# A change to a kernel

A Trainium2 kernel in raw Bass for eight cores. Each change is traced through the code before it is run; then its result is given, and at the end why.

## The inputs

From the reference program:

~~~python
D_MODEL = 2048
BATCH = 8
SEQ = 2048
DEPTH = 1
CHUNK = 64
SUB_CHUNK = 16
N_SUB = CHUNK // SUB_CHUNK
A_HEADS = 8
A_HEAD_DIM = 128
A_WIDTH = A_HEADS * A_HEAD_DIM
B_HEADS = 4
B_KEY_DIM = 128
B_VAL_DIM = 256
B_KEY_WIDTH = B_HEADS * B_KEY_DIM
B_VAL_WIDTH = B_HEADS * B_VAL_DIM
GK_RANK = 16
GATE_LOGIT_NORMALIZER = 16.0
IN_WIDTH = 4 * A_WIDTH + 2 * B_KEY_WIDTH + 2 * B_VAL_WIDTH + GK_RANK + 2 * D_MODEL
FFN_HIDDEN = -(-(8 * D_MODEL) // (3 * 256)) * 256
N_MOD = 6
EPS = 1e-6
kernel_name = "hgrn2_gla_parallel_hybrid_adaln"
def setup_inputs(seed: int = 0) -> dict:
    key = jax.random.key(seed)
    ks = jax.random.split(key, 20)
    D, L = D_MODEL, DEPTH
    def nrm(k, shape, s):
        return jax.random.normal(k, shape, jnp.float32) * s
    return {
        "x": nrm(ks[0], (BATCH, SEQ, D), 1.0),
        "c": nrm(ks[1], (BATCH, D), 1.0),
        "w_ada": nrm(ks[2], (L, D, N_MOD * D), 0.5 * D ** -0.5),
        "b_ada": nrm(ks[3], (L, N_MOD * D), 0.01),
        "norm1_w": 1.0 + nrm(ks[4], (L, D), 0.02),
        "w_in": nrm(ks[5], (L, D, IN_WIDTH), D ** -0.5),
        "w_gk2": nrm(ks[6], (L, GK_RANK, B_KEY_WIDTH), GK_RANK ** -0.5),
        "b_gk2": nrm(ks[7], (L, B_KEY_WIDTH), 0.01),
        "lb_param": nrm(ks[8], (L + 1, A_WIDTH), 0.5),
        "a_norm_w": 1.0 + nrm(ks[9], (L, A_HEAD_DIM), 0.02),
        "b_norm_w": 1.0 + nrm(ks[10], (L, B_VAL_DIM), 0.02),
        "w_up_a": nrm(ks[11], (L, A_WIDTH, D), A_WIDTH ** -0.5),
        "w_up_b": nrm(ks[12], (L, B_VAL_WIDTH, D), B_VAL_WIDTH ** -0.5),
        "w_o": nrm(ks[13], (L, D, D), D ** -0.5),
        "norm2_w": 1.0 + nrm(ks[14], (L, D), 0.02),
        "w_ffn_in": nrm(ks[15], (L, D, 2 * FFN_HIDDEN), D ** -0.5),
        "w_ffn_out": nrm(ks[16], (L, FFN_HIDDEN, D), FFN_HIDDEN ** -0.5),
        "final_norm_w": 1.0 + nrm(ks[17], (D,), 0.02),
    }
~~~

## The kernel

This version passes the check below. Parts that the changes do not touch are left out, as marked.

~~~python
import numpy as np
import concourse.bass as bass
import concourse.mybir as mybir
from concourse.bass_utils import run_bass_kernel_spmd
from contextlib import ExitStack
F32 = mybir.dt.float32
BF16 = mybir.dt.bfloat16
AF = mybir.ActivationFunctionType
ALU = mybir.AluOpType
D = 2048
T = 2048
ST = 1024
NST = T // ST
EPS = 1e-6
KB = 1024
NSLOT = 10
SM_BADA = 0
SM_N1 = 96
SM_N2 = 112
SM_NF = 128
SM_LB0 = 144
SM_LB1 = 152
SM_ANW = 160
SM_BNW = 161
SM_BGK = 163
SM_CT = 167
NSM = 183
HEADS = [('B', 0), ('A', 0), ('A', 1), ('B', 1), ('A', 2), ('A', 3), ('B', 2), ('A', 4), ('A', 5), ('B', 3), ('A', 6), ('A', 7)]
NSTEP = {'A': 8, 'B': 12, 'C': 8}
TAIL = {
    'A': [['T1'], ['A0', 'KV0'], ['A1'], ['O00', 'KV1'], ['N0'], ['O10'], ['N1'], []],
    'B': [['A0', 'KV0'], ['A1'], ['O00'], ['O01', 'KV1'], ['N0'], ['O10'], ['O11'], ['N1']],
# ... lines 33 to 40 stand in the diff
        mine = steps.setdefault(at, [])
        for _ in range(parts):
            if n % 4 == 0 and n > 0:
                mine.append(('turn', blk + n // 4 - 1))
            mine.append(('part', blk + n // 4, n % 4))
# ... lines 46 to 57 stand in the diff
class Count:
    def __init__(self, h, name):
        self.h = h
        self.name = name
        self.n = 0
        self.marks = {}
    def up(self, key=None, by=1):
        self.n += by
        if key is not None:
            self.marks[key] = self.n
        return by
    def at(self, key):
        return self.marks.get(key, 1) if Count.counting else self.marks[key]
    counting = False
class Uses:
    def __init__(self):
        self.n = 0
        self.at = {}
class NoIns:
    def then_inc(self, sem, by=1):
        return self
class NoEngine:
    def wait_ge(self, sem, value):
        return None
    def matmul(self, *a, **k):
        return NoIns()
    def transpose(self, *a, **k):
        return NoIns()
    def activation(self, *a, **k):
        return NoIns()
    def tensor_tensor(self, *a, **k):
        return NoIns()
    def tensor_scalar(self, *a, **k):
        return NoIns()
    def scalar_tensor_tensor(self, *a, **k):
        return NoIns()
    def tensor_copy(self, *a, **k):
        return NoIns()
# ... lines 96 to 101 left out
def build_nc():
# ... lines 103 to 120 left out
    with es:
        R1b = es.enter_context(nc.sbuf_tensor("R1", [128, 64 * KB // 4], F32))
        R23b = es.enter_context(nc.sbuf_tensor("R23", [128, 94 * KB // 4], F32))
        WRb = es.enter_context(nc.sbuf_tensor("WR", [128, NSLOT * 4 * KB // 4], F32))
        CSb = es.enter_context(nc.sbuf_tensor("CS", [128, 21 * KB // 4], F32))
        PBb = es.enter_context(nc.psum_tensor("PB", [128, 4096], F32))
        def mem(base, off, n, dt, parts=128):
            size = n * (2 if dt == BF16 else 4)
            ap = base[0:parts, off // 4:(off + size) // 4]
# ... lines 130 to 212 left out
        class SevenLong:
            def __init__(self, kh, keeps):
# ... lines 215 to 219 left out
                def place(n, k):
                    at = n * kh + k
                    return mem(WRb, FEW * 4096 + at * 1024, 512, BF16) if at < 16 else r23(56 * KB + (at - 16) * 1024, 512, BF16)
# ... lines 223 to 228 left out
                def temp(n):
                    return lambda k, m: (mem(WRb, FEW * 4096 + (n * kh + k) * 1024, m * 512, BF16) if n * kh + k < 16
# ... lines 231 to 296 left out
        product7 = sem("part_product_done")
# ... lines 298 to 300 left out
        every = [product7, act_seven, dve_seven, dve_sum, *full_pd, *free_pd, *full.values(), *free.values(), pe_sq, pe_ada, act_small, act_sq, act_norm, act_h,
                 act_front, act_tail, dve_small, dve_mod, dve_x, dve_h, dve_front, dve_state, dve_y, dve_mg, dve_res, dve_out]
        wsem = [es.enter_context(nc.semaphore(f"weights_landed_{i}")) for i in range(NSLOT)]
# ... lines 304 to 309 left out
        class Ring(Uses):
            def clear(self):
                self.size = NSLOT
                self.next = 0
                self.turn = [0] * NSLOT
                self.user = [None] * NSLOT
            def take(self, key):
                i = self.next if self.next < self.size else 0
                self.next = (i + 1) % self.size
# ... lines 319 to 321 left out
        ring = Ring()
# ... lines 323 to 366 left out
        def slot_ap(key, n, dt=BF16):
            return mem(WRb, ring.at.get(key, (0, 1))[0] * 4096, n, dt)
        def wait_loaded(e, key):
            i, turn = ring.at.get(key, (0, 1))
# ... lines 371 to 379 left out
        def pe_half(e, key, wkey, chunks, hf, each=None, width=128):
# ... lines 381 to 392 left out
        def pe_seven(e, key, prev, w1, w2, X, read_c, t1):
# ... lines 394 to 399 left out
            def part(name, out, lhs, rhs, first):
# ... lines 401 to 403 left out
                ins.then_inc(product7.h, product7.up((key, name)))
# ... lines 405 to 432 left out
            part('P4', C, a22, X.T['T4'], False)
# ... lines 434 to 447 left out
        def pe_squares(e, src, acc, key, first, last, halves=(0, 1)):
            for hf in halves:
                ins = e.matmul(bank(acc + hf), ones, H(src, hf), start=first, stop=last)
# ... lines 451 to 593 left out
        def pe_heads(e, s):
# ... lines 595 to 602 left out
            for i, (kind, h) in enumerate(HEADS):
                for slot in range(NSTEP[kind]):
# ... lines 605 to 610 left out
                    if s == 0 and (i, slot) in ADA_AT:
                        pe_ada_pd(e, blk)
                    elif s == 0 and (i, slot - 1) in ADA_AT:
                        pe_turn_pd(e, blk)
                        blk += 1
        def pe_merge(e, s):
# ... lines 617 to 631 left out
            for fc in range(2, 16):
# ... lines 633 to 635 left out
                if s == 0:
                    pe_ada_steps(e, ADA_MERGE[fc])
            back(15)
            if s == 0:
                pe_ada_steps(e, ADA_MERGE[16])
# ... lines 641 to 683 left out
        def weights_of(key):
            name = {'o7': 'o', 'fo7': 'fo'}[key[0]]
            return (name, *key[1:]), (name, *key[1:-1], key[-1] + 1)
        def pe_seven_add(e, X, key, two_ago, first):
# ... lines 688 to 690 left out
            def part(name, out, lhs, rhs, begins):
# ... lines 692 to 694 left out
                ins.then_inc(product7.h, product7.up((key, name)))
# ... lines 696 to 719 left out
            part('P4', B, w2[:, half:2 * half], X.T['T4'], False)
# ... lines 721 to 723 left out
        def pe_out(e, s):
# ... lines 725 to 741 left out
            pairs_left([('o7', s, fc) for fc in OUT7])
            for hf in range(2):
                for fc in range(OUT_LAST, 16):
# ... lines 745 to 759 left out
        def pe_ffn(e, s, before):
# ... lines 761 to 768 left out
            pull = iter(range(17)) if s + 1 < NST else iter(())
# ... lines 770 to 782 left out
            for q in range(4):
# ... lines 784 to 792 left out
                if plain_quarter(s, q):
# ... lines 794 to 805 left out
        def plain_quarter(s, q):
            return q == 3 and s + 1 < NST
# ... lines 808 to 824 left out
                    pe_squares(e, sqG[(fc - 1) % 2], B_T, ('g', s, fc - 1), fc == 1, False)
        def pe_fo_two(e, s, q):
            rows = actT[0:GROUP[q]]
            for hf in range(2):
                pe_half(e, ('fo', s, q, 0, hf), ('fo', s, q, 0), rows, hf, each=pe_hidden(e, s, q, hf))
            u = [pd_use(('fo', s, q, 1, hf)) for hf in range(2)]
            wait_pair_free(e, u[0])
            wait_loaded(e, ('fo', s, q, 1))
            w = slot_ap(('fo', s, q, 1), 2048)
            p = pair_of(u[0])
            for hf in (1, 0):
                for kc, row in enumerate(rows):
                    ins = e.matmul(bank(u[hf] % 4), w[:, kc * 128:(kc + 1) * 128], H(row, hf), start=kc == 0, stop=kc == len(rows) - 1)
                ins.then_inc(full_pd[p].h, full_pd[p].up(('fo', s, q, 1, hf)))
        def pe_fo_pair(e, s, q, n, extra):
            key = ('fo7', s, q, 2 + 2 * n)
            out_set[key] = out_banks(n, extra)
            if n == 1:
                wait_pd_read(e)
            pe_seven_add(e, seven_l[q], key, ('fo7', s, q, 2 * n - 2) if n > 1 else None, n == 0)
        def pairs_left(keys):
            first = (pd.n % 4) // 2
            odd = keys[-1] if len(keys) % 2 == 0 else keys[-2]
            left[first] = [(dve_seven, (odd, 'x12b'))]
            left[1 - first] = [(dve_seven, (odd, 'x21')), (dve_seven, (keys[-1], 'x21'))]
        def pe_fo(e, s, q):
            pe_fo_two(e, s, q)
            e.wait_ge(act_norm.h, act_norm.at(('rsD', s, 1)))
            for n in range(7):
                pe_fo_pair(e, s, q, n, (4, 5))
            pairs_left([('fo7', s, q, 2 + 2 * n) for n in range(7)])
        def pe_fo_squares(e, s, before):
            for fc, hf in before:
                key = ('g', s, fc, 1 if hf is None else hf)
                e.wait_ge(act_sq.h, act_sq.at(key))
                pe_squares(e, sqG[fc % 2], B_T, key, fc == 0, fc == 15, halves=(0, 1) if hf is None else (hf,))
        def pe_fo_last(e, s):
# ... lines 862 to 874 stand in the diff
            pe_fo_squares(e, s, before)
        def tensor_program(e):
            e.wait_ge(dve_small.h, dve_small.at('ones'))
            e.wait_ge(act_small.h, act_small.at('cond'))
            def turn(n):
                blk = OPEN[n]
                bank_use(B_O, ('turn', blk))
                wait_bank_free(e, B_O)
                wait_bank_read(e, B_S, ('ada', blk))
                pe_ada_turn(e, blk, bank(B_O), full[B_O], ('turn', blk))
            def add_chunks(g):
                for name in EARLY:
                    for hf in range(2):
                        key = (name, 0, 0, hf)
                        if g == 0:
                            e.wait_ge(csem[name], 16)
                            if name == 'k':
                                spare_use(B_T + hf, key)
                                e.wait_ge(act_norm.h, act_norm.at(('rsA',)))
                            else:
                                wait_pair_free(e, pd_use(key))
                        for c in range(4 * g, 4 * g + 4):
                            if name == EARLY[0] and hf == 0:
                                if c % 2 == 0:
                                    e.wait_ge(act_h.h, act_h.at(('h', 0, c)))
                                else:
                                    e.wait_ge(dve_h.h, dve_h.at(('h', 0, c)))
                            ins = e.matmul(pd_ap(key), early[name][:, c * 128:(c + 1) * 128], H(hT[c], hf), start=c == 0, stop=c == 15)
                        if g == 3:
                            done = full[B_T + hf] if name == 'k' else full_pd[pair_of(pd.at[key])]
                            ins.then_inc(done.h, done.up(key))
            for n, blk in enumerate(OPEN):
                bank_use(B_S, ('ada', blk))
                wait_bank_free(e, B_S)
                for kq in range(4):
                    pe_ada_part(e, blk, kq, B_S * 512, full[B_S], ('ada', blk))
                    if kq == 0 and n > 0:
# ... lines 912 to 1043 left out
        def act_heads(e, s):
            blk = 8
            for i, (kind, h) in enumerate(HEADS):
                for slot in range(NSTEP[kind]):
# ... lines 1048 to 1053 left out
                    if s == 0 and (i, slot) in ADA_AT:
# ... lines 1055 to 1061 left out
        def act_merge(e, s):
# ... lines 1063 to 1073 left out
            def gates7(fc):
# ... lines 1075 to 1080 left out
                e.wait_ge(product7.h, product7.at((key, 'P2')))
# ... lines 1082 to 1096 left out
            for fc in range(2, 16):
                if s == 0:
                    act_ada_steps(e, ADA_MERGE[fc])
                gates7(fc)
            if s == 0:
                act_ada_steps(e, ADA_MERGE[16])
        def act_p1(e, key, dst):
            e.wait_ge(product7.h, product7.at((key, 'P1')))
            e.activation(out=dst, in_=seven_bank(key, 0), func=AF.Copy).then_inc(act_seven.h, act_seven.up((key, 'p1')))
        def act_out(e, s):
            def square(fc):
                if fc >= 2:
                    e.wait_ge(pe_sq.h, pe_sq.at(('o', s, fc - 2, 1)))
                out_written(e, s, fc, 1)
                e.activation(out=sqD[fc % 2], in_=xres[fc], func=AF.Square).then_inc(act_sq.h, act_sq.up(('o', s, fc, 1)))
            for n, fc in enumerate(OUT7):
# ... lines 1113 to 1115 left out
                if n == 0:
                    square(0)
                e.wait_ge(product7.h, product7.at((key, 'P1')))
                e.activation(out=B, in_=A, func=AF.Copy).then_inc(act_seven.h, act_seven.up((key, 'seed')))
                square(fc - 2 if n > 0 else 1)
                if n > 0:
                    square(fc - 1)
            square(OUT_LAST - 2)
            square(OUT_LAST - 1)
            for hf in range(2):
                for fc in range(OUT_LAST, 16):
                    two = (fc - 2, 1) if hf == 0 and fc < OUT_LAST + 2 else (fc - 2, hf) if fc >= OUT_LAST + 2 else (14 + fc % 2, 0)
                    e.wait_ge(pe_sq.h, pe_sq.at(('o', s, *two)))
                    wait_evicted(e, ('o', s, fc, hf))
                    e.activation(out=H(sqD[fc % 2], hf), in_=H(xres[fc], hf), func=AF.Square).then_inc(act_sq.h, act_sq.up(('o', s, fc, hf)))
                    if hf == 1:
                        act_norm2(e, s, 0, NORM2[fc - OUT_LAST])
        def out_written(e, s, fc, hf):
            if 2 <= fc < OUT_LAST:
# ... lines 1135 to 1150 left out
        def act_ffn(e, s):
# ... lines 1152 to 1168 left out
            def gate7(jj):
# ... lines 1170 to 1175 left out
                e.wait_ge(product7.h, product7.at((key, 'P2')))
# ... lines 1177 to 1181 left out
            one = iter(range(17)) if s + 1 < NST else iter(())
            two = iter(range(17, 33)) if s + 1 < NST else iter(())
# ... lines 1184 to 1197 left out
            for q in range(4):
                for j in range(3 if q == 0 else 0, GROUP[q]):
                    if q == 0 and s == 0:
                        act_ada_steps(e, ADA_FFN.get(j, ()))
                    gate7(G0[q] + j)
                    if takes_input(q, j):
                        ahead(one)
                if plain_quarter(s, q):
                    for fc in range(16):
                        ahead(two)
                        if fc >= 2:
                            e.wait_ge(pe_sq.h, pe_sq.at(('g', s, fc - 2)))
                        wait_evicted(e, ('fo', s, 3, fc, 1))
                        e.activation(out=sqG[fc % 2], in_=xres[fc], func=AF.Square).then_inc(act_sq.h, act_sq.up(('g', s, fc)))
                elif q < 3:
                    for n in range(7):
                        act_fo_seed(e, s, q, n)
                else:
                    act_fo_last(e, s)
            if s + 1 < NST:
                act_gk_low(e, s + 1)
                e.wait_ge(pe_sq.h, pe_sq.at(('g', s, 15)))
                act_rsqrt(e, rsG, pq, D, ('rsG', s))
        def wait_seed(e, n, plain, pairs):
            if n < 2:
                wait_evicted(e, (*plain, n, 1))
            else:
                e.wait_ge(dve_seven.h, dve_seven.at(((pairs, *plain[1:], 2 * n - 2 if n > 2 else 4), 'x21')))
        def act_fo_seed(e, s, q, n):
            key = ('fo7', s, q, 2 + 2 * n)
            A, _, B = (bank(b) for b in out_set.get(key, (0, 0, 0)))
            wait_seed(e, n, ('fo', s, q), 'fo7')
            e.wait_ge(product7.h, product7.at((key, 'P1')))
            e.activation(out=B, in_=A, func=AF.Copy).then_inc(act_seven.h, act_seven.up((key, 'seed')))
        def act_fo_last(e, s):
            def square(fc):
                if fc >= 2:
# ... lines 1235 to 1262 stand in the diff
                wait_evicted(e, ('fo', s, 3, fc, 1 if fc < 2 else hf))
        def scalar_program(e):
            e.wait_ge(csem['smalls'], 16)
            e.wait_ge(dve_small.h, dve_small.at('ones'))
            e.activation(out=condw.rearrange("p (k w) -> p k w", w=32)[:, :, 0:1], in_=sm(SM_CT, 16).rearrange("p (k o) -> p k o", o=1),
                         func=AF.Silu).then_inc(act_small.h, act_small.up('cond'))
            e.wait_ge(dve_small.h, dve_small.at('lbt'))
            e.activation(out=lb, in_=lbt, func=AF.Sigmoid).then_inc(act_small.h, act_small.up('lb'))
            e.wait_ge(act_small.h, act_small.n)
            e.activation(out=omlb, in_=lb, func=AF.Identity, bias=1.0, scale=-1.0).then_inc(act_small.h, act_small.up())
            e.wait_ge(act_small.h, act_small.n)
            e.activation(out=fsc, in_=omlb, func=AF.Identity, scale=0.5).then_inc(act_small.h, act_small.up('fsc'))
            e.activation(out=nanw, in_=sm(SM_ANW), func=AF.Identity, scale=-1.0).then_inc(act_small.h, act_small.up('nanw'))
            e.activation(out=nbgk, in_=sm(SM_BGK, 4), func=AF.Identity, scale=-1.0).then_inc(act_small.h, act_small.up('nbgk'))
            e.wait_ge(act_small.h, act_small.n)
            def row(n):
                blk = OPEN[n]
                e.wait_ge(full[B_S].h, full[B_S].at(('ada', blk)))
                e.activation(out=row_of(blk), in_=bank(B_S), func=AF.Copy).then_inc(free[B_S].h, free[B_S].up())
            for n in range(2):
                for c in range(8 * n, 8 * n + 8):
                    if c >= 2:
                        e.wait_ge(pe_sq.h, pe_sq.at(('a', c - 2)))
                    e.wait_ge(x0sem[c // 2], 16)
                    e.activation(out=sqA0[c % 2], in_=xall[c], func=AF.Square).then_inc(act_sq.h, act_sq.up(('a', c)))
                row(n)
            e.wait_ge(pe_sq.h, pe_sq.at(('a', 15)))
            act_rsqrt(e, rsA, pq, D, ('rsA',))
            for g in range(4):
                e.wait_ge(dve_mod.h, dve_mod.at(('a1', g)))
                for c in range(4 * g, 4 * g + 4, 2):
                    e.wait_ge(dve_x.h, dve_x.at(('a', c)))
                    e.activation(out=hT[c], in_=xall[c], func=AF.Identity, bias=col(mod, c), scale=col(a1, c)).then_inc(
                        act_h.h, act_h.up(('h', 0, c)))
                if g < 3:
                    row(2 * g + 2)
                    row(2 * g + 3)
# ... lines 1300 to 1313 left out
        def dve_front_part(e, s, i, slot):
# ... lines 1315 to 1337 left out
            else:
                if slot == 3:
# ... lines 1340 to 1342 left out
                    for f in range(2):
                        dve_self(e, dve_front)
                        v4 = H(F2, f).rearrange("p (b two t) -> p b two t", two=2, t=64)
# ... lines 1346 to 1378 left out
        def dve_step(e, s, i, step):
# ... lines 1380 to 1385 left out
            elif step[:2] == 'KV':
# ... lines 1387 to 1389 left out
                dve_self(e, dve_state)
                e.tensor_copy(out=state(0), in_=pers_of(i) if hf == 0 else state(nch)).then_inc(dve_state.h, dve_state.up())
                e.wait_ge(full[B_O].h, full[B_O].at((step, s, i)))
                e.wait_ge(dve_front.h, dve_front.at(('ebl', s, i, 1)))
                hh = nch // 2
                last = {}
                for ci in range(nch):
                    last[kv_place(C, nch * hf + ci, ci)[0]] = ci
                for ci in range(nch):
                    c = nch * hf + ci
                    bk, sl = kv_place(C, c, ci)[:2]
                    dve_self(e, dve_state)
                    ins = e.scalar_tensor_tensor(out=state(ci + 1), in0=state(ci), scalar=col(S.ebl, c), in1=bank(bk)[:, sl * dv:(sl + 1) * dv],
                                                 op0=ALU.mult, op1=ALU.add)
                    if last[bk] == ci:
                        ins.then_inc(free[bk].h, free[bk].up())
                        wait_bank_read(e, bk, (step, s, i))
                    else:
                        ins.then_inc(dve_state.h, dve_state.up())
                    if ci == hh - 1:
                        dve_self(e, dve_state)
                        e.tensor_copy(out=S_bf[:, 0:hh * dv], in_=state(0, hh)).then_inc(dve_state.h, dve_state.up(('sbf', s, i, hf, 0)))
                e.tensor_copy(out=S_bf[:, hh * dv:nch * dv], in_=state(hh, hh)).then_inc(dve_state.h, dve_state.up(('sbf', s, i, hf, 1)))
                if hf == 1:
                    e.tensor_copy(out=pers_of(i), in_=state(nch)).then_inc(dve_state.h, dve_state.up())
        def dve_norm(e, s, i, hf):
            kind, h = HEADS[i]
            S = set_of(i)
            ne = geom(i)[1]
            for ec in range(ne):
                e.wait_ge(act_tail.h, act_tail.at(('rstd', s, i, hf)))
                dve_self(e, dve_y)
                e.tensor_tensor(out=t_t, in0=o_sb[ec if ne > 1 else hf], in1=rstd_t, op=ALU.mult).then_inc(dve_y.h, dve_y.up())
                dve_self(e, dve_y)
                wait_evicted(e, ('g%d' % ec, s, i, 1))
                nw = nanw if kind == 'A' else col(sm(SM_BNW, 2), ec)
                y = yT[h] if kind == 'A' else yT[8 + 2 * h + ec]
# ... lines 1427 to 1433 stand in the diff
                dve_out.h, dve_out.up(('out', s, fc)))
# ... lines 1435 to 1445 stand in the diff
                        for fc in [next(ends) for _ in range(FINISH[slot])]:
                            dve_whole(e, s - 1, fc)
                    while due:
                        dve_norm(e, s, *due.pop(0))
                    if i > 0:
                        for step in TAIL[HEADS[i - 1][0]][slot] if slot < 8 else ():
                            dve_step(e, s, i - 1, step)
                            if step[0] == 'N':
                                due.append((i - 1, int(step[1])))
                    if s == 0 and (i, slot - 1) in ADA_AT:
                        dve_turn_pd(e, blk)
                        blk += 1
        def dve_t(e, key, X, name, a, b, op):
            e.tensor_tensor(out=X.WT[name], in0=a, in1=b, op=op).then_inc(dve_sum.h, dve_sum.up((key, name)))
        def dve_s(e, key, w1, w2, X, name):
            half = X.kh * 128
            a11, a12 = slot_ap(w1, 2 * half)[:, 0:half], slot_ap(w1, 2 * half)[:, half:2 * half]
            a21, a22 = slot_ap(w2, 2 * half)[:, 0:half], slot_ap(w2, 2 * half)[:, half:2 * half]
            if name == 'S3':
                wait_loaded(e, w1)
                wait_loaded(e, w2)
                out, x, y, op = X.S3, a11, a21, ALU.subtract
            elif name == 'S1':
                out, x, y, op = a21, a21, a22, ALU.add
                e.wait_ge(dve_sum.h, dve_sum.at((key, 'S3')))
            elif name == 'S2':
                out, x, y, op = X.S2, a21, a11, ALU.subtract
                e.wait_ge(dve_sum.h, dve_sum.at((key, 'S1')))
            else:
                out, x, y, op = X.S4, a12, X.S2, ALU.subtract
                e.wait_ge(dve_sum.h, dve_sum.at((key, 'S2')))
            e.tensor_tensor(out=out, in0=x, in1=y, op=op).then_inc(dve_sum.h, dve_sum.up((key, name)))
        def dve_u2(e, key, X, n):
            e.wait_ge(act_seven.h, act_seven.at((key, 'p1')))
            e.wait_ge(product7.h, product7.at((key, 'P6')))
            e.tensor_tensor(out=X.U2[n % 2], in0=seven_bank(key, 1), in1=X.U2[n % 2], op=ALU.add).then_inc(dve_seven.h, dve_seven.up((key, 'u2')))
        def dve_u3(e, key, X, n):
            e.wait_ge(product7.h, product7.at((key, 'P7')))
            dve_self(e, dve_seven)
            e.tensor_tensor(out=X.U3, in0=seven_bank(key, 2), in1=X.U2[n % 2], op=ALU.add).then_inc(dve_seven.h, dve_seven.up((key, 'u3')))
        def dve_c22(e, key, X):
            e.wait_ge(product7.h, product7.at((key, 'P5')))
            e.wait_ge(dve_seven.h, dve_seven.at((key, 'u3')))
            e.tensor_tensor(out=X.U3, in0=seven_bank(key, 3), in1=X.U3, op=ALU.add).then_inc(dve_seven.h, dve_seven.up((key, 'c22')))
        def dve_c21(e, key, X, n, mark):
            e.wait_ge(product7.h, product7.at((key, 'P4')))
            e.tensor_tensor(out=seven_bank(key, 2), in0=seven_bank(key, 2), in1=X.U2[n % 2], op=ALU.add).then_inc(dve_seven.h, dve_seven.up((key, mark)))
        def dve_c12(e, key, X, n):
            e.wait_ge(product7.h, product7.at((key, 'P3')))
# ... lines 1495 to 1512 left out
        def dve_merge(e, s):
# ... lines 1514 to 1554 left out
            for fc in range(2, 16):
# ... lines 1556 to 1560 left out
                if s == 0:
                    dve_ada_steps(e, ADA_MERGE[fc])
# ... lines 1563 to 1565 left out
            if s == 0:
                dve_ada_steps(e, ADA_MERGE[16])
# ... lines 1568 to 1581 left out
        def dve_out7_operands(e, s):
            X, key = seven_o, ('o7', s, OUT7[0])
            e.wait_ge(product7.h, product7.at((('m', s, 15), 'P3')))
# ... lines 1585 to 1593 left out
        def dve_seven_add(e, X, key, nxt, gate, wait_x, between=None):
            fc = key[-1]
            A, Dd, B = (bank(b) for b in out_set.get(key, (0, 0, 0)))
            def add(name, part, out, f, hf, after=None):
                e.wait_ge(product7.h, product7.at((key, part)))
# ... lines 1599 to 1606 left out
                    if key[0] == 'f':
                        dve_s(e, key, ('fg', *key[1:]), ('fu', *key[1:]), seven_f, name)
                    else:
                        dve_s(e, key, *weights_of(key), X, name)
            sums(key, 'S4')
            add('x22a', 'P5', Dd, fc + 1, 1)
            add('x12a', 'P6', B, fc, 1)
            add('x11', 'P2', A, fc, 0)
            if between is not None:
                between()
            add('x22b', 'P7', B, fc + 1, 1, 'x22a')
            if nxt is not None:
                sums(nxt, 'S3', 'S1')
            add('x12b', 'P3', Dd, fc, 1, 'x12a')
            if nxt is not None:
                sums(nxt, 'S2')
            add('x21', 'P4', B, fc + 1, 0)
        def dve_fo(e, s, q):
            X, first = seven_l[q], ('fo7', s, q, 2)
            def make(name):
                for out, a, b, op in X.make[name]:
                    ins = e.tensor_tensor(out=out, in0=a, in1=b, op=op)
                ins.then_inc(dve_sum.h, dve_sum.up((first, name)))
                e.wait_ge(dve_sum.h, dve_sum.at((first, name)))
            def whole(fc):
                wait_product(e, ('fo', s, q, fc, 1))
                key = ('fo', s, q, fc, 0)
                dve_gated(e, s, q, fc)
                e.scalar_tensor_tensor(out=xres[fc], in0=pd_ap(key, 1024), scalar=col(mod, 80 + fc), in1=xres[fc], op0=ALU.mult, op1=ALU.add).then_inc(
                    read_of(key).h, read_of(key).up(by=2))
            e.wait_ge(dve_seven.h, dve_seven.n)
            make('T3')
            make('T2')
            whole(0)
            for name in ('S3', 'S1'):
                dve_s(e, first, *weights_of(first), X, name)
            wait_product(e, ('fo', s, q, 1, 0))
# ... lines 1644 to 1650 stand in the diff
                dve_seven_add(e, X, key, nxt, 80, lambda f: dve_gated(e, s, q, f), (lambda: whole(1)) if n == 0 else None)
        def dve_gated(e, s, q, fc):
            if s == 0 and q == 0 and fc % 4 == 0:
                wait_bank_read(e, B_O, ('turn', 20 + fc // 4))
# ... lines 1655 to 1666 stand in the diff
                dve_finish(e, s, fc, hf)
        def dve_finish(e, s, fc, hf):
            if fc == 0:
                e.wait_ge(act_norm.h, act_norm.at(('rsG', s, hf)))
            fo_written(e, s, fc, hf)
            e.scalar_tensor_tensor(out=H(xres[fc], hf), in0=H(xres[fc], hf), scalar=sm(SM_NF + fc), in1=H(rsG, hf), op0=ALU.mult, op1=ALU.mult).then_inc(
                dve_out.h, dve_out.up(('out', s, fc, hf)))
        def dve_norm2(e, s, hf, n):
            for _ in range(n):
                k = norm2_at.get(('dve', s, hf), 0)
                norm2_at[('dve', s, hf)] = k + 1
                if 1 <= k <= 16:
                    c = k - 1
                    if c == 0:
                        e.wait_ge(act_norm.h, act_norm.at(('rsD', s, hf)))
                    if c >= 4:
                        e.wait_ge(act_h.h, act_h.at(('h2', s, hf, c - 4)))
                    out_written(e, s, c, hf)
                    e.tensor_tensor(out=tmE[c % 4], in0=H(xres[c], hf), in1=H(rsD, hf), op=ALU.mult).then_inc(dve_res.h, dve_res.up(('tm', s, hf, c)))
        def dve_ffn(e, s):
            def times(j, hf=None):
                if hf is None:
                    wait_evicted(e, ('fg', s, j, 1))
                    wait_product(e, ('fu', s, j, 1))
                    key = ('fu', s, j, 0)
                    e.tensor_tensor(out=actT[j], in0=pd_ap(key, 1024), in1=sg, op=ALU.mult).then_inc(read_of(key).h, read_of(key).up(by=2))
                else:
                    wait_evicted(e, ('fg', s, j, hf))
                    key = ('fu', s, j, hf)
                    wait_product(e, key)
                    e.tensor_tensor(out=H(actT[j], hf), in0=pd_ap(key), in1=H(sg, hf), op=ALU.mult).then_inc(read_of(key).h, read_of(key).up())
            X = seven_f
            first = ('f', s, 3)
            def sums(jj, *names):
                for name in names:
                    dve_s(e, ('f', s, jj), ('fg', s, jj), ('fu', s, jj), X, name)
            def local(jj):
# ... lines 1704 to 1709 left out
            def pair7(jj, begins, ends):
# ... lines 1711 to 1716 left out
                if not ends:
                    sums(jj + 1, 'S3', 'S1')
                dve_c22(e, key, X)
                if not ends:
# ... lines 1721 to 1726 left out
                if ends:
# ... lines 1728 to 1747 left out
            pull = iter(range(16)) if s + 1 < NST else iter(())
# ... lines 1749 to 1756 left out
            for q in range(4):
# ... lines 1758 to 1761 left out
                if plain_quarter(s, q):
# ... lines 1763 to 1772 left out
        def vector_program(e):
# ... lines 1774 to 1811 left out
            for s in range(NST):
# ... lines 1813 to 1820 left out
                for hf in range(2):
                    for fc in range(OUT_LAST, 16):
                        dve_out_part(e, s, fc, hf)
                        if hf == 1:
                            dve_norm2(e, s, 0, NORM2[fc - OUT_LAST])
                dve_ffn(e, s)
        def load(e, key, src, n, sem_, last, dt=BF16):
            i = ring.take(key)
            if ring.user[i] is not None:
                c, k = ring.user[i]
                e.wait_ge(c.h, c.at(k))
            e.dma_start(out=slot_ap(key, n, dt), in_=src).then_inc(wsem[i], 16)
            ring.user[i] = (sem_, last)
        def load_seven(e, key, src, of):
            load(e, key, src, 2048, product7, (of, 'P3'))
        def load_up(e, key, src):
            load(e, key, src, 1024, full[5], (*key, 1))
        def load_tile(e, key, src, n=2048):
            last = (*key, 1)
            load(e, key, src, n, full_pd[pair_of(pd.at[last])], last)
# ... lines 1841 to 1843 left out
        def gpsimd_program(e):
# ... lines 1845 to 1853 left out
            for s in range(NST):
                blk = 8
                for i, (kind, h) in enumerate(HEADS):
# ... lines 1857 to 1860 left out
                    for n, (name, at) in enumerate(tiles):
                        if s == 0 and i == 0 and name in EARLY:
                            continue
                        load_tile(e, (name, s, i), w_in_d[at])
                        if s == 0 and (i, 2 * n) in ADA_AT:
                            load_ada(e, blk, full_pd[pair_of(pd.at[('ada', blk)])], ('ada', blk))
                            blk += 1
                def back(fc):
                    load_up(e, ('ub', s, fc), w_upb_d[fc])
                    load_up(e, ('ua', s, fc), w_upa_d[fc])
                for fc in range(2):
                    load_tile(e, ('ma', s, fc), w_in_d[56 + fc])
                    load_tile(e, ('mb', s, fc), w_in_d[72 + fc])
                back(0)
                back(1)
                for fc in range(2, 16):
                    load_seven(e, ('ma', s, fc), w_in_d[56 + fc], ('m', s, fc))
                    load_seven(e, ('mb', s, fc), w_in_d[72 + fc], ('m', s, fc))
                    if fc > 2:
                        back(fc - 1)
                    if s == 0:
                        load_ada_steps(e, ADA_MERGE[fc])
                back(15)
                for fc in range(16):
                    if 2 <= fc < OUT_LAST:
                        load(e, ('o', s, fc), w_o_d[fc], 2048, product7, (('o7', s, fc // 2 * 2), 'P4'))
                    else:
                        load_tile(e, ('o', s, fc), w_o_d[fc])
                one = iter(range(17)) if s + 1 < NST else iter(())
                two = iter(range(17, 33)) if s + 1 < NST else iter(())
                def ahead(parts):
                    for k in parts:
                        if k < 16:
                            load(e, ('x', s + 1, 0, k), xT[k, :, (s + 1) * ST:(s + 2) * ST], 1024, pe_sq, ('n', k), F32)
                        elif k > 16:
                            c = k - 17
                            load(e, ('x', s + 1, 1, c), xT[c, :, (s + 1) * ST:(s + 2) * ST], 1024, act_h, ('h', s + 1, c), F32)
                        return
                for t in range(6):
                    load_tile(e, (('fg', 'fu')[t % 2], s, t // 2), w_fi_d[(t % 2) * 44 + t // 2])
# ... lines 1901 to 1910 stand in the diff
                        load_seven(e, ('fu', s, jj), w_fi_d[44 + jj], ('f', s, jj))
                        if takes_input(q, j):
                            ahead(one)
# ... lines 1914 to 1922 stand in the diff
                        else:
                            load(e, key, src, n, product7, (('fo7', s, q, fc // 2 * 2), 'P4'))
                        if plain_quarter(s, q):
                            ahead(two)
        def sync_program(e):
            e.dma_start(out=cm, in_=cst_d[:, 640:1152]).then_inc(csem['cm'], 16)
            e.dma_start(out=smalls, in_=smalls_d[:, :]).then_inc(csem['smalls'], 16)
            e.dma_start(out=wgk2, in_=wgk2_d[:, :]).then_inc(csem['wgk2'], 16)
            for pair in range(8):
                e.dma_start(out=r23(pair * 8192, 2048, F32), in_=x0_d[pair]).then_inc(x0sem[pair], 16)
            for s in range(NST):
                tok = slice(s * ST, (s + 1) * ST)
                e.wait_ge(product7.h, product7.at((('m', s, 15), 'P3')))
                for fc in range(8):
                    e.dma_start(out=xres[fc], in_=xT[fc, :, tok]).then_inc(xsem[fc], 16)
                for fc in range(8, 16):
                    if fc == 8:
# ... lines 1940 to 1946 stand in the diff
                    for hf in range(2):
                        part = slice(s * ST + hf * 512, s * ST + hf * 512 + 512)
                        for fc in range(16):
                            e.wait_ge(dve_out.h, dve_out.at(('out', s, fc, hf)))
                            e.dma_start(out=outT[fc, :, part], in_=H(xres[fc], hf)).then_inc(osem[fc], 16)
            for fc in range(16):
                e.wait_ge(osem[fc], 16 * (NST + 1))
        def programs(pe, act, dve, pool, sp):
            for c in every:
                c.n = 0
            pd.n = 0
            ring.clear()
            for b in banks.values():
                b.n = 0
            norm2_at.clear()
            spare.clear()
            left.clear()
            tensor_program(pe)
            scalar_program(act)
            vector_program(dve)
            gpsimd_program(pool)
            sync_program(sp)
        Count.counting = True
        none = NoEngine()
        programs(none, none, none, none, none)
        Count.counting = False
        programs(nc.tensor, nc.scalar, nc.vector, nc.gpsimd, nc.sync)
    return nc
def _colchunks(W):
    K, N = W.shape
    return np.ascontiguousarray(W.reshape(K // 128, 128, N // 128, 128).transpose(2, 1, 0, 3)).reshape(N // 128, 128, (K // 128) * 128)
def _pcol(v):
    return np.ascontiguousarray(v.reshape(-1, 128).T)
def make_consts():
    ident = np.eye(128, dtype=np.float32)
    j = np.arange(128)[:, None]
    i = np.arange(128)[None, :]
# ... lines 1984 to 2038 left out
~~~

## The check

Each version is built for the chip and then run in the instruction-level simulator with its race detector on. The run must end, and the outputs must be finite and agree with the reference within bounds. A version can fail by a data race, a semaphore race, a deadlock, NaN or inf, wrong values, a read of memory that it has not written, or a refusal by the build. The simulator fills memory that was never written with NaN and refuses most reads of bytes that still belong to an earlier tile. The race detector takes semaphore waits and drains, with what follows from them, as order. Queue order serves between TensorE's matmuls and transposes, except in the row-tile case below; on another engine it does not order a compute instruction's write after an earlier compute instruction's read, whatever the distance. It also counts as data races, when nothing orders them, two engines on one PSUM bank and 32-partition quadrant, reads included; two matmuls from different row tiles of one tiling mode into one bank and quadrant; and two Pool instructions in which different Q7 cores both read or both write the same 16 partitions, the cores being counted from each operand's start partition. A wait on an engine's compute instruction covers its earlier compute instructions. Most reads of SBUF or PSUM bytes last written under another tensor's name are refused, padding included.

## Change 1, to the kernel above

~~~diff
--- before.py
+++ after.py
@@ -33,8 +33,9 @@
 }
 OUT7 = [2, 4, 6, 8]
 OUT_LAST = 10
+FO_LAST = 8
 NORM2 = [1, 3, 3, 3, 4, 4]
-ADA_AT = [(1, 0), (2, 4), (3, 8), (5, 0), (6, 4), (7, 4), (9, 0), (10, 0)]
+ADA_AT = [(1, 4), (2, 4), (3, 8), (5, 0), (6, 4), (7, 4), (9, 0), (10, 4)]
 def ada_steps(blk, counts):
     steps, n = {}, 0
     for at, parts in counts:
@@ -46,12 +47,13 @@
             n += 1
     mine.append(('turn', blk + n // 4 - 1))
     return steps
-ADA_MERGE = ada_steps(16, [(fc, 2) for fc in range(2, 8)] + [(fc, 1) for fc in range(8, 16)] + [(16, 0)])
+ADA_MERGE = ada_steps(16, [(fc, 1) for fc in range(2, 10)] + [(fc, 2) for fc in range(10, 16)] + [(16, 0)])
 ADA_FFN = ada_steps(21, [(j, 2) for j in range(3, 8)] + [(8, 1), (9, 1), (10, 0)])
 GROUP = [12, 12, 10, 10]
 G0 = [0, 12, 24, 34]
 FEW = 6
-FINISH = [2, 3, 2, 0, 1, 1, 0, 1, 2, 2, 2, 0]
+FINISH = [2, 3, 3, 0, 1, 1, 0, 1, 2, 2, 1, 0]
+FINAL = [5, 6, 7, 4, 0, 1, 2, 3, 8, 9, 10, 11, 12, 13, 14, 15]
 OPEN = [4, 0, 5, 1, 6, 2, 7, 3]
 EARLY = ['v0', 'v1', 'k']
 OWN = {'A': {6: ['V0']}, 'B': {8: ['V0'], 9: ['V1'], 10: ['K']}, 'C': {}}
@@ -862,13 +864,13 @@
             pe_fo_two(e, s, 3)
             wait_banks_67(e)
             before = [(0, None), (1, None)]
-            for n in range(4):
+            for n in range(3):
                 pe_fo_pair(e, s, 3, n, (6, 7))
                 pe_fo_squares(e, s, before)
                 before = [(2 + 2 * n, None), (3 + 2 * n, None)]
-            pairs_left([('fo7', s, 3, 2 + 2 * n) for n in range(4)])
+            pairs_left([('fo7', s, 3, 2 + 2 * n) for n in range(3)])
             for hf in range(2):
-                for fc in range(OUT_LAST, 16):
+                for fc in range(FO_LAST, 16):
                     pe_half(e, ('fo', s, 3, fc, hf), ('fo', s, 3, fc), actT[0:GROUP[3]], hf)
                     pe_fo_squares(e, s, before)
                     before = [(fc, hf)]
@@ -1235,28 +1237,28 @@
                     e.wait_ge(pe_sq.h, pe_sq.at(('g', s, fc - 2, 1)))
                 fo_written(e, s, fc, 1)
                 e.activation(out=sqG[fc % 2], in_=xres[fc], func=AF.Square).then_inc(act_sq.h, act_sq.up(('g', s, fc, 1)))
-            for n in range(4):
+            for n in range(3):
                 if n == 0:
                     square(0)
                 act_fo_seed(e, s, 3, n)
                 square(2 * n if n > 0 else 1)
                 if n > 0:
                     square(2 * n + 1)
-            square(8)
-            square(9)
+            square(FO_LAST - 2)
+            square(FO_LAST - 1)
             for hf in range(2):
-                for fc in range(OUT_LAST, 16):
-                    two = (fc - 2, 1) if hf == 0 and fc < OUT_LAST + 2 else (fc - 2, hf) if fc >= OUT_LAST + 2 else (14 + fc % 2, 0)
+                for fc in range(FO_LAST, 16):
+                    two = (fc - 2, 1) if hf == 0 and fc < FO_LAST + 2 else (fc - 2, hf) if fc >= FO_LAST + 2 else (14 + fc % 2, 0)
                     e.wait_ge(pe_sq.h, pe_sq.at(('g', s, *two)))
                     fo_written(e, s, fc, hf)
                     e.activation(out=H(sqG[fc % 2], hf), in_=H(xres[fc], hf), func=AF.Square).then_inc(act_sq.h, act_sq.up(('g', s, fc, hf)))
-                    if hf == 1 and fc == OUT_LAST:
+                    if hf == 1 and fc == FO_LAST:
                         e.wait_ge(pe_sq.h, pe_sq.at(('g', s, 15, 0)))
                         act_rsqrt(e, H(rsG, 0), bank(B_T), D, ('rsG', s, 0))
             e.wait_ge(pe_sq.h, pe_sq.at(('g', s, 15, 1)))
             act_rsqrt(e, H(rsG, 1), bank(B_T + 1), D, ('rsG', s, 1))
         def fo_written(e, s, fc, hf):
-            if 2 <= fc < OUT_LAST:
+            if 2 <= fc < FO_LAST:
                 key = ('fo7', s, 3, fc // 2 * 2)
                 e.wait_ge(dve_seven.h, dve_seven.at((key, 'x12b' if fc % 2 == 0 else 'x21')))
             else:
@@ -1427,7 +1429,7 @@
                 e.scalar_tensor_tensor(out=H(y, hf), in0=t_t, scalar=nw, in1=H(S.G[ec], hf), op0=ALU.mult, op1=ALU.mult).then_inc(
                     dve_y.h, dve_y.up(('y', s, i, hf, ec)))
         def dve_whole(e, s, fc):
-            if fc == 0:
+            if fc == FINAL[0]:
                 e.wait_ge(act_norm.h, act_norm.at(('rsG', s)))
             wait_evicted(e, ('fo', s, 3, fc, 1))
             e.scalar_tensor_tensor(out=xres[fc], in0=xres[fc], scalar=sm(SM_NF + fc), in1=rsG, op0=ALU.mult, op1=ALU.mult).then_inc(
@@ -1435,11 +1437,11 @@
         def dve_heads(e, s):
             blk = 8
             due = []
-            ends = iter(range(16))
+            ends = iter(FINAL)
             for i, (kind, h) in enumerate(HEADS):
                 for slot in range(NSTEP[kind]):
-                    if s > 0 and i == 1 and slot == 0:
-                        for k in range(16):
+                    if s > 0 and i == 1 and slot in (0, 4):
+                        for k in FINAL[0:4] if slot == 0 else FINAL[4:16]:
                             e.wait_ge(osem[k], 16 * s)
                     dve_front_part(e, s, i, slot)
                     if s > 0 and i == 0:
@@ -1644,7 +1646,7 @@
             make('T1')
             dve_s(e, first, *weights_of(first), X, 'S2')
             make('T4')
-            last = 7 if q < 3 else 4
+            last = 7 if q < 3 else (FO_LAST - 2) // 2
             for n in range(last):
                 key = ('fo7', s, q, 2 + 2 * n)
                 nxt = ('fo7', s, q, 4 + 2 * n) if n + 1 < last else ('f', s, G0[q + 1]) if q < 3 else None
@@ -1655,12 +1657,12 @@
         def dve_fo_last(e, s):
             due = [(fc, 0) for fc in range(16)]
             for hf in range(2):
-                for fc in range(OUT_LAST, 16):
+                for fc in range(FO_LAST, 16):
                     key = ('fo', s, 3, fc, hf)
                     wait_product(e, key)
                     e.scalar_tensor_tensor(out=H(xres[fc], hf), in0=pd_ap(key), scalar=col(mod, 80 + fc), in1=H(xres[fc], hf), op0=ALU.mult, op1=ALU.add).then_inc(
                         read_of(key).h, read_of(key).up())
-                    if hf == 1 and fc >= OUT_LAST + 2:
+                    if hf == 1 and fc >= FO_LAST + 2:
                         for _ in range(2 if fc < 15 else 0):
                             dve_finish(e, s, *due.pop(0))
             for fc, hf in due + [(fc, 1) for fc in range(16)]:
@@ -1901,10 +1903,10 @@
                 for q in range(4):
                     for j in range(3 if q == 0 else 0, GROUP[q]):
                         jj = G0[q] + j
-                        if q > 0 and j == 3:
+                        if q > 0 and j == 2:
                             for i in range(FEW, NSLOT):
                                 ring.user[i] = (product7, (('fo7', s, q - 1, 14), 'P4'))
-                            ring.size = NSLOT
+                            ring.size, ring.next = NSLOT, FEW
                         elif j == GROUP[q] - 2 and not plain_quarter(s, q):
                             ring.size = FEW
                         load_seven(e, ('fg', s, jj), w_fi_d[jj], ('f', s, jj))
@@ -1914,9 +1916,13 @@
                         elif q == 0 and s == 0:
                             load_ada_steps(e, ADA_FFN.get(jj, ()))
                     for fc in range(16):
+                        if q == 3 and fc == FO_LAST + 4 and not plain_quarter(s, q):
+                            for i in range(FEW, NSLOT):
+                                ring.user[i] = (product7, (('fo7', s, q, FO_LAST - 2), 'P4'))
+                            ring.size, ring.next = NSLOT, FEW
                         key = ('fo', s, q, fc)
                         src, n = w_fo_d[fc, :, G0[q] * 128:(G0[q] + GROUP[q]) * 128], GROUP[q] * 128
-                        if plain_quarter(s, q) or fc == 0 or (q == 3 and fc >= OUT_LAST):
+                        if plain_quarter(s, q) or fc == 0 or (q == 3 and fc >= FO_LAST):
                             load_tile(e, key, src, n)
                         elif fc == 1:
                             load(e, key, src, n, full_pd[pair_of(pd.at[(*key, 0)])], (*key, 0))
@@ -1940,7 +1946,7 @@
                         e.wait_ge(full[5].h, full[5].at(('ua', s, 15, 1)))
                     e.dma_start(out=xres[fc], in_=xT[fc, :, tok]).then_inc(xsem[fc], 16)
                 if s + 1 < NST:
-                    for fc in range(16):
+                    for fc in FINAL:
                         e.wait_ge(dve_out.h, dve_out.at(('out', s, fc)))
                         e.dma_start(out=outT[fc, :, tok], in_=xres[fc]).then_inc(osem[fc], 16)
                 else:
~~~

### Trace

1. The hunks in order.
 - Constants: `FO_LAST = 8`. `ADA_AT` moves (1,0) to (1,4) and (10,0) to (10,4). `ADA_MERGE` gets one part at fc 2–9 and two at fc 10–15. `FINISH` is redistributed. `FINAL` is a new order.
 - `pe_fo_last`: three pairs, then plain chunks 8–15.
 - `act_fo_last` and `fo_written`: the same split, touching `sqG`, `rsG`, `act_sq`, `pe_sq`.
 - `dve_whole` and `dve_heads`: `FINAL` order, with the `osem` waits split over slots 0 and 4 of head 1.
 - `dve_fo` and `dve_fo_last`: pair count and plain range.
 - Pool: the ring reopens at j == 2 with `ring.next = FEW`, and reopens again at fc == 12 of the last quarter.
 - Sync: stage-0 outputs leave in `FINAL` order.

2. `ADA_AT`. The Pool test is `(i, 2 * n) in ADA_AT`, so (1,4) and (10,4) mean n = 2. Heads 1 and 10 are kind A with 8 steps, and (2,4), (6,4), (7,4) are already A heads using that form. PE, ACT and DVE test the same list, and the turn comes at slot 5 < 8. There are still eight entries, so `blk` runs 8 to 15.

3. `ADA_MERGE`. The old total is 6·2 + 8·1 = 20 parts and the new one is 8·1 + 6·2 = 20, so five blocks 16–20. By hand: fc 2–5 give 16.0–16.3; fc 6 gives turn 16 and 17.0; fc 9 gives 17.3; fc 10 gives turn 17, 18.0, 18.1; fc 15 ends 20.3; 16 holds turn 20. Could one part per fc pin ring slots too long at the start? A full fc makes five loads then, as fc 8–15 did before, where blocks 19 and 20 spread over four fc each. Fourth parts still fall on odd fc and turns on even fc, and a `[turn, part, part]` step already stood at fc 4 and 6. No new step shape arises. The bodies of the ada steps are left out.

4. Does the last quarter of stage 1 cover each chunk once? Chunks 0 and 1 come from `pe_fo_two`; n = 0, 1, 2 have keys 2, 4, 6 and cover 2–7; chunks 8–15 are plain. DVE has `last = (8 - 2) // 2 = 3`, ACT seeds three times, and Pool loads 2–7 against `('fo7', …)` 'P4' and the rest with `load_tile`. All agree.

5. `pairs_left` now gets three keys, an odd count, so `odd = keys[-2]`, which is key 4. One pair waits key 4's 'x12b'; the other waits key 4's 'x21' and key 6's 'x21'. Quarters 0–2 take this branch with seven keys, also ending on an even n. The body of `out_banks` is left out, but `odd` picks by parity, and n = 2 and n = 6 share it.

6. Squares. PE: pair 0 then squares 0, 1; pair 1 then 2, 3; pair 2 then 4, 5; plain (8,0) then 6, 7; then (8,0) after (9,0). ACT: squares 0, 1 around seed 0; seed 1 then 2, 3; seed 2 then 4, 5; then 6, 7. Buffer reuse: (8,0) waits (6,1), (9,0) waits (7,1), (10,0) waits (8,0), (8,1) waits (14,0), (10,1) waits (8,1). Each names the last reader of that half of `sqG[fc % 2]` or a later TensorE instruction.

7. Could `rsG` form a cycle? ACT at (8,1) waits pe_sq (15,0), which PE issues after `pe_half` of (8,1), and whose square ACT has already made. DVE first calls `dve_finish` at fc = 10, hf = 1, after evicting (8,1) and (9,1). It then pops 2 for fc 10–14, leaving 6 of 16, and the closing loop does 6 + 16. ACT's last half-0 reads come before the rsG that `dve_finish` waits for. No cycle.

8. All eight plain tiles 8–15 must stay resident, since hf 1 rereads them. With six slots the seventh load would wait for a hf-1 use that PE cannot reach. The new lines close this: 8–11 take four slots of 0–5, and at fc 12 the ring reopens with `ring.next = FEW`, so 12–15 take 6–9. Those bytes hold the pair temporaries (`mem(WRb, FEW * 4096 + …)`). The user is set to key 6's 'P4', the last product by DVE's add order and the mark that frees pair weights. PE reaches it with chunks 0–7 only, already loaded. A tile of 1280 bf16 is 2560 bytes, inside 4096.

9. Reopening at j == 2 for q > 0. The user stays `('fo7', s, q - 1, 14)` 'P4', so the temporaries are protected as at j == 3. Pool now stalls one j earlier: can that P4 need j = 2? DVE's `nxt` for pair 14 is `('f', s, G0[q + 1])`, which needs j = 0 only, already loaded. After 6–9 the ring goes to slot 0, perhaps a newer tile than slot 3's; each load waits for its own slot's user. For example, waiting on f of j = 1 needs at most the sums of j = 2, now in 6 and 7. No dependence on a later load appears.

10. When the ring shrinks, `take` sends next ≥ 6 to 0. Tiles from j = GROUP−2 on lie in 0–5, and `dve_fo` begins with `e.wait_ge(dve_seven.h, dve_seven.n)` after the last pair, so older weights in 6–9 are consumed. For input tiles in 6–9 the ACT lag is in unprinted lines.

11. `FINAL` is a permutation of 0–15, and `FINISH` sums to 2+3+3+0+1+1+0+1+2+2+1+0 = 16. `dve_whole` waits rsG at `FINAL[0]`, which is indeed first. Sync waits 'out' marks in the same order. Final `osem` values are 16 + 32 = 48 = 16·3.

12. The split wait: at head 1 slot 0 only chunks 5, 6, 7, 4 are known to have left; the others only at slot 4. Does anything in slots 0–3 write chunks 0–3 or 8–15? Candidates are the front of head 1 and head 0's tail steps A0, KV0, A1, O00, O01, KV1. The due `dve_norm` of N0 runs at slot 5, after the second wait. The addresses of the sets, states and `o_sb` are in left-out lines, as are the ACT waits, so this stays open. The chosen group 4–7 and its early finish, by slot 1 of head 0, fit a layout in which only those bytes are reused first.

13. Weighing: the residency of eight tiles, the odd pair count, the square waits and the ring jump all close on printed lines. The riskiest new access is the early writing over output chunks after only four `osem` waits; the nearest closing line is `for k in FINAL[0:4] if slot == 0 else FINAL[4:16]`, whose sufficiency depends on addresses not printed. If it fails, it would be a data race between the output DMA and a head write. The forecast is a pass, with that doubt.

Verdict before the run: it passes the check (chance of passing: 71 in 100).

### Result

The version passed the check. It also gave the right result on a Trainium2 chip.

## Why change 1 passed

A near version deadlocked:

~~~text
DeadlockException: Deadlock detected!
simulate(): machine quiescent with 5 timeline(s) still parked — deadlock:
  Core 0: PE waits for PL, PL waits for PE.
  Core 0: PE is stuck at I-21139 (EventSemaphore, just before kernel.py:393): weights_landed_0 (Sem134) is 1296 and must be >= 1312. PL I-33530 (DMACopy, kernel.py:1834) would add 16, but comes 1 instruction after I-33529, where PL is stuck.
  Core 0: PL is stuck at I-33529 (EventSemaphore, just before kernel.py:1834): product_full_0 (Sem100) is 198 and must be >= 199. PE I-21176 (Matmult, kernel.py:393) would add 1, but comes 37 instructions after I-21139, where PE is stuck; 3 more instructions would add to it.
[cut]
~~~

From that version to this one:

~~~diff
--- before.py
+++ after.py
@@ -1917,4 +1917,8 @@
                             load_ada_steps(e, ADA_FFN.get(jj, ()))
                     for fc in range(16):
+                        if q == 3 and fc == FO_LAST + 4 and not plain_quarter(s, q):
+                            for i in range(FEW, NSLOT):
+                                ring.user[i] = (product7, (('fo7', s, q, FO_LAST - 2), 'P4'))
+                            ring.size, ring.next = NSLOT, FEW
                         key = ('fo', s, q, fc)
                         src, n = w_fo_d[fc, :, G0[q] * 128:(G0[q] + GROUP[q]) * 128], GROUP[q] * 128
~~~

The risky place is the last quarter of stage 1. `FO_LAST = 8` makes chunks 8–15 plain, and both `hf` passes read them, so eight tiles must be loaded before PE leaves `hf` 0. The ring still has `FEW` = 6 slots there. A plain tile's slot is released by the mark `last = (*key, 1)`, its second-half product.

The near version lacks the four added lines. Tiles 8–13 fill the six slots, and tile 14 has to wait for (8, 1). PE reaches that only after the `hf` 0 products of 14 and 15. The message shows this cycle: PE lacks `weights_landed_0` 1312, which Pool's I-33530 would add. Pool is stuck one instruction earlier, on `product_full_0` 199, which PE gives 37 instructions after I-21139. The message names no chunk, but the ring gives it: at `j == GROUP[q] - 2` of this quarter the ring goes back to slot 0, so chunk 0 takes slot 4, and tiles 2, 8 and 14 all take slot 0, the slot of `weights_landed_0`. The tile is therefore 14, and the awaited product is (8, 1).

In the passing version, at `fc == FO_LAST + 4`, `ring.size, ring.next = NSLOT, FEW` puts 12–15 in slots 6–9, while 8–11 hold four of slots 0–5. Those slots held pair temporaries, so `ring.user[i]` waits for 'P4' of key 6. PE issues that product before the plain chunks and needs only tiles already loaded. The deciding rule comes from the code: the release mark of a slot must not lie behind a load that needs the slot.

The trace in hindsight. The forecast was right. Step 8 decided it: it foresaw the near version's cycle ("With six slots the seventh load would wait for a hf-1 use that PE cannot reach") and named the lines that close it.

Step 2 is false in one point: "(2,4), (6,4), (7,4) are already A heads". `HEADS[6]` is ('B', 2); only heads 2 and 7 of these are A. The conclusion stands on those two.

Step 4 is false in one point as well: Pool does not load all "the rest with `load_tile`". Chunk 1 goes through `load` with the mark `(*key, 0)`, because `pe_fo_two` runs its halves in the order `(1, 0)`. The coverage that step 4 claims still holds.

Step 12 rested on left-out addresses and a guessed layout. The result settles its doubt for the simulator: no race was reported between the output DMAs and the early head writes. The chip run gave the right result. Steps 3, 5 and 10 also leaned on left-out lines.

To carry over. When a change enlarges a set of weight tiles that a second pass rereads, count the tiles against the ring's slots at that moment, and check that the mark releasing each reused slot can be reached without the load that waits for it.
